# Transformer layer: windowed attention, gated linear recurrence, output projection, gated feed-forward

A Trainium2 kernel in raw Bass, and a series of changes to it. Each change is traced through the code, then its result is given.

The kernel runs one layer on 1024 tokens: normalized projections, attention in 128-token chunks, a four-head gated recurrence, an output projection with residual, and a gated feed-forward block. A Python function `schedule()` builds one list of steps, and each engine walks that list in order and executes the step kinds it handles. Dense matmuls split both operands into high and low parts and sum three products in PSUM; the projection groups and the first 32 out groups rotate over banks 0 to 2, while attention and recurrence use banks 3 to 7. SBUF buffers sit at fixed offsets and are reused between heads, and named semaphores with running counts order every producer against its readers and every reader against the next writer.

## The inputs

The reference program's inputs, by name, type and shape:

~~~text
x: float32 [1, 1024, 1024]
norm1_gain: float32 [1, 1024]
w_in: float32 [1, 1024, 2816]
hgrn_lb_logits: float32 [2, 512]
hgrn_out_gain: float32 [1, 128]
q_norm_gain: float32 [1, 64]
k_norm_gain: float32 [1, 64]
attn_sinks: float32 [1, 8]
w_out: float32 [1, 1024, 1024]
norm2_gain: float32 [1, 1024]
w_ffn_gate: float32 [1, 1024, 2816]
w_ffn_up: float32 [1, 1024, 2816]
w_ffn_down: float32 [1, 2816, 1024]
~~~

## The kernel

This version passes the check below. Parts that the changes do not touch are left out, as marked.

~~~python
from contextlib import ExitStack
import concourse.bass as bass
from concourse import mybir
ALU = mybir.AluOpType
ACT = mybir.ActivationFunctionType
AX = mybir.AxisListType
F32 = mybir.dt.float32
F32R = mybir.dt.float32r
BF16 = mybir.dt.bfloat16
I8 = mybir.dt.int8
P = 128
D = 1024
T = 1024
KT = D // P
HALF = 512
NH = 4
NC = T // P
HD = 64
AH, KVH = 8, 2
GRP = AH // KVH
VW = (NH * P + KVH * HD) // 2
F = 2816
FT = F // P
EPS = 1e-6
TINY = 1e-18
NEG = -1e30
LEVELS = 7
KB = 1024
N_PROJ = 5 + 3 * NH
N_UNITS = N_PROJ + 9
V_FIRST = 5
LAG = 3
H0_EXTRA = 6
OC_EXTRA = 4
OUT_EARLY = 12
def schedule():
    def proj(tiles):
        return [("P", 2 * u + half, part) for u in tiles for half in range(2) for part in range(4)]
    def tile(hd, j):
        return 5 + 3 * hd + j
    def out(group):
        parts = (2, 2, 1)[group]
        return [("O", 16 * group + g, part) for g in range(16) for part in range(parts)]
    def weights_after(d):
        if d[0] == "P" and d[1] % 2 == 1 and d[2] == 3:
            return d[1] // 2 + 2
        if d[0] == "O" and d[1] < 32 and d[1] % 4 == 3 and d[2] == 1:
            return N_PROJ + d[1] // 4 + 2
        return N_UNITS
    def mix(dense, steps, lead=0):
        res, k, n = [], 0, len(dense) - lead
        for seen, d in enumerate(dense, 1):
            res.append(d)
            if weights_after(d) < N_UNITS:
                res.append(("W", weights_after(d)))
            while k < len(steps) and seen >= lead and k * n <= (seen - lead) * len(steps):
                res += steps[k]
                k += 1
        for s in steps[k:]:
            res += s
        return res
    dense = [d for hh in range(NH) for j in range(3) for d in proj([tile(hh, j)])]
    dense[-8:] = [("P", 2 * N_PROJ - 2 + half, part) for part in range(4) for half in range(2)]
    n_p = len(dense)
    dense += out(0) + out(1)
    taken = [0]
    def take(n):
        taken[0] += n
        return dense[taken[0] - n:taken[0]]
    order = [("W", 0), ("W", 1)]
    order += [("V", n, t) for n in range(2) for t in range(NC) if (n, t) > (0, V_FIRST)]
    for u in range(5):
        order += mix(proj([u]), [[("AM", u - 1)], [("AN", u - 1)]] if u else [], lead=3)
        order += [("AS", u)]
    order += mix(take(4), [[("AM", 4)], [("AN", 4)]], lead=2)
    units = 2 * NC
    steps = []
    for i in range(units + LAG + 1):
        steps.append([s for s in (("PV", i - LAG - 1), ("TR", i - LAG), ("SC", i), ("SE", i - 1), ("SN", i - 2))
                      if 0 <= s[1] < units])
    order += mix(take(20), steps[:units + LAG], lead=1)
    order += [("H1", 0)]
    steps = [steps[units + LAG], [("HK", 0)], [("HQ", 0)], [("HS", 0)], [("H2", 0)], [("LV", 0, 0)],
             [("KT", 0), ("KE", 0)], [("LV", 0, 1)]]
    order += mix(take(8 + H0_EXTRA), steps)
    for h in range(NH):
        last = h == NH - 1
        steps = []
        for lv in range(LEVELS + 1):
            steps.append([("LM", h, lv)] + ([("LV", h, lv + 2)] if lv + 2 < LEVELS else []))
        if h:
            steps[1] += [("OM", h - 1)]
            steps[2] += [("ON", h - 1)]
        if last:
            steps[3] += [("FD", 1), ("FD", 0), ("MS", 6)]
            order += mix(take(n_p + 32 - taken[0]), steps)
            order += [("FD", 2), ("FD", 3), ("F", 0)]
            steps = [[("OC", h, c)] for c in range(NC)] + [[("OS", h)], [("OM", h)], [("ON", h)], [("MS", 7)]]
            steps[2] += [("F", 1)]
            steps[5] += [("F", 2)]
            order += mix(take(len(dense) - taken[0]), steps)
        else:
            if h == NH - 2:
                order += mix(take(n_p - taken[0]), steps[:6])
                order += [("MS", 0), ("MS", 1)] + steps[6] + [("MS", 2), ("MS", 3)] + steps[7]
            else:
                order += mix(take(24 * (h + 2) - taken[0]), steps)
            order += [("H1", h + 1)]
            steps = [[("OC", h, c)] for c in range(NC)] + [[("OS", h)]]
            steps[0] += [("HK", h + 1)]
            steps[1] += [("HQ", h + 1)]
            steps[3] += [("HS", h + 1)]
            steps[4] += [("H2", h + 1)]
            steps[5] += [("LV", h + 1, 0)]
            steps[7] += [("KT", h + 1)]
            steps[8] += [("KE", h + 1), ("LV", h + 1, 1)]
            if h == NH - 2:
                steps[6] += [("MS", 4)]
                steps[8] += [("MS", 5)]
                order += mix(take(OUT_EARLY), steps)
            else:
                order += mix(take(8 + OC_EXTRA), steps, lead=1)
    order += [("FD", 4), ("FD", 5)] + [("O", 32 + g, 0) for g in range(4)]
    for m in range(KT):
        order += [("N2", m)]
        order += [("O", 36 + 2 * m + half, 0) for half in range(2) if m < KT - 2]
    order += [("F", 3), ("F", 4), ("F", 5)]
    return order
def build(nc, xT, wv, wproj, wo_a, wo_b, wo_c, wg, wu, wd, gain1, gain2, lbl, ogain, qgain, kgain, sinks, yT):
    ctx = ExitStack()
    with ctx:
        used = {}
        def at(name, kb, shape, dt=F32):
            return nc.alloc_sbuf_tensor_at(name, shape, dt, offset=16640 + int(kb * KB))
        def sem(name):
            return ctx.enter_context(nc.semaphore(name))
# ... lines 137 to 142 left out
        S = at("S", 5.5, [P, 2, P])
# ... lines 144 to 181 left out
        K = at("K", 147, [P, T])
        Q = at("Q", 151, [P, T])
        B = at("B", 155, [P, T])
        DD = [at("D0", 159, [P, T]), at("D1", 163, [P, T])]
        M = [at("M0", 167, [P, T]), at("M1", 171, [P, T])]
        A = at("A", 175, [P, T])
        X0 = at("X0", 179, [P, T])
        KDT = at("KDT", 183, [P, NC, P])
# ... lines 190 to 192 left out
        def qi(hh):
            return rec[:, hh + 1, :] if hh < NH - 1 else X0[:, :]
        def on_tmp(hh):
            return (X0, X0, rawf, M[0])[hh]
# ... lines 197 to 208 left out
        ps = ctx.enter_context(nc.psum_tensor("ps", [P, 8, HALF], F32))
# ... lines 210 to 225 left out
        s_scm, s_masked, s_amx, s_anm, s_asn = (sem("scores"), sem("scores_masked"), sem("row_max"),
                                                sem("row_nmax"), sem("sink_arg"))
        s_exp, s_den, s_rden, s_prob = sem("att_exp"), sem("att_den"), sem("att_rden"), sem("probs")
        s_tr, s_pte0, s_pte1 = sem("probs_t"), sem("probs_t_prev_evac"), sem("probs_t_cur_evac")
        s_pv, s_attev = sem("att_out"), sem("att_out_evac")
        s_sig, s_kq, s_lnf, s_scan, s_gm = sem("sigmoids"), sem("k_and_q"), sem("log_f"), sem("decay_sums"), sem("swish_g")
        s_eb, s_qi, s_d2, s_e2, s_kd = sem("exp_b"), sem("qi"), sem("tail_sum"), sem("exp_tail"), sem("kd")
        s_kt, s_kte = sem("kd_t"), sem("kd_t_evac")
        s_lvs, s_lve, s_lvm, s_lmm, s_cp = sem("lv_sub"), sem("lv_exp"), sem("lv_mul"), sem("lv_product"), sem("lv_kept")
        s_kv, s_oc, s_st, s_oev = sem("state_product"), sem("chunk_output"), sem("state"), sem("o_evac")
        s_osq, s_oss, s_oln, s_ors, s_on1, s_on = (sem("o_square"), sem("o_sum"), sem("o_ln"), sem("o_rstd"),
                                                   sem("o_normed"), sem("o_done"))
        s_mhi, s_mlo = sem("mix_hi"), sem("mix_lo")
        s_omm, s_oadd = sem("out_group"), sem("out_added")
        s_nsq, s_nacc, s_nss, s_nln, s_nrs = (sem("n2_square"), sem("n2_added"), sem("n2_sum"), sem("n2_ln"),
                                              sem("n2_rstd"))
        s_u2hi, s_u2lo = sem("u2_hi"), sem("u2_lo")
        s_fraw = [sem(f"fraw{p}_in") for p in range(6)]
        s_fhi, s_flo = sem("ffn_w_hi"), sem("ffn_w_lo")
        s_gsc, s_gr = sem("gate_scaled"), sem("silu_scaled")
        s_fmm, s_silu, s_hid, s_hhi, s_hlo = (sem("gate_up_group"), sem("gate_silu"), sem("hidden"),
                                              sem("hidden_hi"), sem("hidden_lo"))
        s_dmm, s_dadd = sem("down_group"), sem("down_added")
        s_out = sem("y_out")
        order = schedule()
        N_CONST = 6
        VP = KT * VW // 2
        def nk(i):
            return P if i < 2 else 2 * P
        def tr_count(i):
            return i + 1 if i < 2 else 2 * i
        def unit_used(u):
            return (s_pmm, 2 * (u + 1)) if u < N_PROJ else (s_omm, 4 * (u - N_PROJ + 1))
        def out_bank(g):
            return (2 * N_PROJ + g) % 3 if g < 32 else (0, 1, 2, 7)[g % 4]
        def ffn_bank(first, p, half):
            return ((3, 4), (5, 6), (0, 1), (2, 7))[p][half] if first else 2 * p + half
        block = ctx.enter_context(nc.Block())
        @block.sync
        def _(sp):
            xv = xT.rearrange("(k p) t -> k p t", p=P)
            sp.dma_start(g1, gain1).then_inc(s_g1, 16)
            for k in range(KT):
                sp.dma_start(x[:, k, :], xv[k, :, :]).then_inc(s_x[k], 16)
                if k < 2:
                    sp.dma_start(vraw[:, k * VP:(k + 1) * VP], wv[0, :, k * VP:(k + 1) * VP]).then_inc(s_vraw[k], 16)
            for dst, src in ((g2, gain2), (lb_in, lbl), (og, ogain), (sink, sinks), (qg, qgain), (kg, kgain)):
                sp.dma_start(dst, src).then_inc(s_const, 16)
            for step in order:
                if step[0] == "W":
                    u = step[1]
                    if u >= 2:
                        sp.wait_ge(s_wlo, u - 1)
                    if u < N_PROJ:
                        src = wproj[u, :, :]
                    elif u < N_PROJ + 4:
                        src = wo_a[u - N_PROJ, :, :]
                    elif u < N_PROJ + 8:
                        src = wo_b[u - N_PROJ - 4, :, :]
                    else:
                        src = wo_c
# ... lines 287 to 292 left out
                if step == ("MS", 0):
                    sp.wait_ge(s_pmm, 2 * N_PROJ)
                    for k in range(KT):
                        sp.dma_start(h[:, k, :], xv[k, :, :]).then_inc(s_x[k], 16)
                if step[0] == "FD":
                    p = step[1]
                    sp.wait_ge(*((s_on, 3), (s_kq, 8), (s_lmm, 64), (s_lmm, 64), (s_oc, 32), (s_on, 4))[p])
                    sp.dma_start(fraw[p][:, :], (wg[0], wu[0], wg[1], wu[1], wd[0], wd[1])[p]).then_inc(s_fraw[p], 16)
            with sp.Fori(0, FT // 2 - 1) as i:
# ... lines 302 to 313 left out
        def _(pool):
            n0 = [0]
            def step0(ins):
                n0[0] += 1
                ins.then_inc(s_pool0, 1)
                pool.wait_ge(s_pool0, n0[0])
# ... lines 320 to 338 left out
            for lv in range(LEVELS):
                L = 1 << lv
# ... lines 341 to 352 left out
            for step in order:
# ... lines 354 to 361 left out
                elif step[0] == "H2":
                    hh = step[1]
                    pool.wait_ge(s_eb, 2 * hh + 1)
                    pool.wait_ge(s_kq, 2 * hh + 2)
                    if hh == NH - 1:
                        pool.wait_ge(s_on, 2)
                    nc.gpsimd.tensor_tensor(qi(hh), Q[:, :], DD[0][:, :], ALU.mult).then_inc(s_qi, 1)
                elif step[0] == "LV":
                    _, hh, lv = step
                    L = 1 << lv
# ... lines 372 to 395 left out
        def _(act):
# ... lines 397 to 421 left out
            def value_out(g):
                n, t = g // NC, g % NC
                act.wait_ge(s_vmm, g + 1)
                nc.scalar.activation(v[:, t, n * VW:(n + 1) * VW], ps[:, g % 8, 0:VW], ACT.Copy,
                                     scale=rtok[:, t:t + 1]).then_inc(s_vev, 1)
            for g in range(V_FIRST + 1):
                value_out(g)
            for step in order:
                kind = step[0]
                if kind == "W":
                    u = step[1]
                    act.wait_ge(s_wraw[u % 2], 16 * (u // 2 + 1))
                    if u >= 2:
                        act.wait_ge(*unit_used(u - 2))
                    n = 6 * P if N_PROJ + 4 <= u < N_PROJ + 8 else 8 * P
                    nc.scalar.activation(whi[u % 2][:, 0:n], wraw[u % 2][:, 0:n], ACT.Copy).then_inc(s_whi, 1)
                    if u == 1:
# ... lines 439 to 448 left out
                elif kind == "AN":
                    i = step[1]
                    act.wait_ge(s_ass, 2 * i + 2)
                    if i:
                        act.wait_ge(s_an, i)
                    nc.scalar.activation(ars[:, :], ps[:, 3:5, :], ACT.Ln, scale=1.0 / HD, bias=eps)\
                        .then_inc(s_aln, 1)
                    act.wait_ge(s_aln, i + 1)
                    nc.scalar.activation(ars[:, :], ars[:, :], ACT.Exp, scale=-0.5).then_inc(s_ars, 1)
                elif kind == "SE":
                    i = step[1]
                    r, n_keys = i % 3, nk(i)
                    act.wait_ge(s_anm, i + 1)
                    for j in range(GRP):
                        nc.scalar.activation(sc[:, r, j, 0:n_keys], sc[:, r, j, 0:n_keys], ACT.Exp,
                                             bias=nmax[:, 4 * r + j:4 * r + j + 1],
                                             accum_out=rsum[:, 4 * r + j:4 * r + j + 1]).then_inc(s_exp, 1)
                    act.wait_ge(s_asn, i + 1)
                    nc.scalar.activation(esink[:, 4 * r:4 * r + 4], esink[:, 4 * r:4 * r + 4], ACT.Exp)\
                        .then_inc(s_exp, 1)
                elif kind == "TR":
                    i = step[1]
                    if i >= 2:
                        act.wait_ge(s_tr, tr_count(i) - 1)
                        act.wait_ge(s_pv, i)
                        nc.scalar.activation(pT[:, 0, :], ps[:, 5, :], ACT.Copy).then_inc(s_pte0, 1)
                elif kind == "PV":
                    i = step[1]
                    if i % 2 == 1:
                        n = i // 2
                        act.wait_ge(s_pv, i + 1)
                        nc.scalar.activation(att[:, :, n * P:(n + 1) * P],
                                             ps[:, 7, :].rearrange("p (i q) -> p i q", q=P), ACT.Copy)\
                            .then_inc(s_attev, 1)
                elif kind == "H1":
                    hh = step[1]
                    act.wait_ge(s_pev, 2 * (5 + 3 * hh + 3))
# ... lines 486 to 496 left out
                elif kind == "H2":
# ... lines 498 to 501 left out
                    if hh >= 2:
                        act.wait_ge(s_st, NC * (hh - 1))
                    nc.scalar.activation(ebt[:, 8 * (hh % 2):8 * (hh % 2) + 8], B[:, P - 1:T:P], ACT.Exp)\
                        .then_inc(s_eb, 1)
                    act.wait_ge(s_d2, hh + 1)
                    nc.scalar.activation(DD[1][:, :], DD[1][:, :], ACT.Exp).then_inc(s_e2, 1)
                elif kind == "KE":
                    hh = step[1]
                    for x2 in range(2):
                        act.wait_ge(s_kt, 2 * hh + x2 + 1)
                        if hh and not x2:
                            act.wait_ge(s_oc, NC * hh)
                        nc.scalar.activation(KDT[:, 4 * x2:4 * x2 + 4, :], ps[:, 3 + x2, :], ACT.Copy)\
                            .then_inc(s_kte, 1)
                elif kind == "LV":
                    _, hh, lv = step
                    L = 1 << lv
# ... lines 519 to 522 left out
                elif kind == "OC":
                    _, hh, c = step
                    if c % 4 == 3:
                        x2 = c // 4
                        act.wait_ge(s_oc, NC * hh + c + 1)
                        nc.scalar.activation(rec[:, hh, x2 * HALF:(x2 + 1) * HALF], ps[:, 5 + x2, :], ACT.Copy)\
                            .then_inc(s_oev, 1)
                elif kind == "OS":
                    hh = step[1]
                    act.wait_ge(s_oev, 2 * hh + 2)
                    if hh:
                        act.wait_ge(*((s_on1, hh), (s_kq, 2 * NH - 1), (s_lmm, 16 * NH))[hh - 1])
                    nc.scalar.activation(on_tmp(hh)[:, :], rec[:, hh, :], ACT.Square).then_inc(s_osq, 1)
                elif kind == "ON":
# ... lines 537 to 542 left out
                elif kind == "MS":
                    i = step[1]
                    if i < 4:
                        act.wait_ge(*((s_ufree, i + 1) if i < 3 else (s_pmm, 2 * N_PROJ)))
                        dst, src = mhi0[:, i, :], att[:, i, :]
                    else:
# ... lines 549 to 553 left out
                elif kind == "N2":
                    m = step[1]
                    act.wait_ge(s_oadd, 32 + 2 * m + 2)
                    nc.scalar.activation(u2hi[:, m, :], h[:, m, :], ACT.Copy, scale=g2[:, m:m + 1])\
                        .then_inc(s_u2hi, 1)
# ... lines 559 to 562 left out
                elif kind == "F":
                    p = step[1]
                    act.wait_ge(s_fraw[p], 16)
                    act.wait_ge(*((s_on, 3), (s_lmm, 64), (s_lmm, 64), (s_oc, 32), (s_on, 4), (s_omm, 48))[p])
                    nc.scalar.activation(fhi[p][:, :], fraw[p][:, :], ACT.Copy).then_inc(s_fhi, 1)
            act.wait_ge(s_nss, 2)
# ... lines 569 to 593 left out
        def _(pe):
            def three(out, whi_, wlo_, xhi_, xlo_, first, last):
                nc.tensor.matmul(out, whi_, xhi_, start=first, stop=False)
                nc.tensor.matmul(out, whi_, xlo_, start=False, stop=False)
                return nc.tensor.matmul(out, wlo_, xhi_, start=False, stop=last)
            def value_part(g, k):
                n, t = g // NC, g % NC
                tok, w = slice(t * P, (t + 1) * P), slice(k * VW, (k + 1) * VW)
                return three(ps[:, g % 8, 0:VW], uhi[:, k, tok], ulo[:, k, tok], vhi[n][:, w], vlo[n][:, w],
                             k == 0, k == KT - 1)
# ... lines 604 to 613 left out
            for half in range(2):
                nc.tensor.matmul(ps[:, 6 + half, :], ones[:, :], sq[:, 0, half * HALF:(half + 1) * HALF],
                                 start=True, stop=True).then_inc(s_ss, 1)
            for k in range(KT):
                mm = value_part(V_FIRST, k)
# ... lines 619 to 625 left out
            for step in order:
# ... lines 627 to 639 left out
                elif kind == "P":
                    _, g, part = step
                    u, half = g // 2, g % 2
                    if part == 0:
                        pe.wait_ge(*((s_vev, NC + g + 1) if g < 3 else (s_pev, g - 2)))
                        pe.wait_ge(s_wlo, u + 1)
                    for k in (part, part + 4) if u == N_PROJ - 1 else (2 * part, 2 * part + 1):
                        w = slice(k * P, (k + 1) * P)
                        t = slice(half * HALF, (half + 1) * HALF)
                        mm = three(ps[:, g % 3, :], whi[u % 2][:, w], wlo[u % 2][:, w], uhi[:, k, t],
                                   ulo[:, k, t], k == 0, k == KT - 1)
                    if u == N_PROJ - 1 and half and part < 3:
                        mm.then_inc(s_ufree, 1)
                    if part == 3:
                        mm.then_inc(s_pmm, 1)
                elif kind == "O":
                    _, g, part = step
                    grp, m, half = g // 16, g % 16 // 2, g % 2
                    u = N_PROJ + g // 4 if grp < 2 else N_UNITS - 1
                    n_k = (4, 3, 1)[grp]
                    if part == 0:
                        if g < 3:
                            pe.wait_ge(s_pev, 2 * N_PROJ + g - 2)
                        elif g < 35:
                            pe.wait_ge(s_oadd, g - 2)
                        elif g == 35:
                            pe.wait_ge(s_st, NH * NC)
                        else:
                            pe.wait_ge(s_oadd, g - 3)
                        pe.wait_ge(s_wlo, u + 1)
                    for k in range(2 * part, min(2 * part + 2, n_k)):
                        if g % 16 == 0:
                            pe.wait_ge(s_mlo, (0, 4, 7)[grp] + k + 1)
                        w0 = m * P if grp == 2 else (m % 2 * n_k + k) * P
                        w, t = slice(w0, w0 + P), slice(half * HALF, (half + 1) * HALF)
                        mhi, mlo = ((mhi0[:, k, t], mlo0[:, k, t]) if grp == 0 else
                                    (mhi1[:, k, t], mlo1[:, k, t]) if grp == 1 else (mhi3[:, t], mlo3[:, t]))
                        mm = three(ps[:, out_bank(g), :], whi[u % 2][:, w], wlo[u % 2][:, w], mhi, mlo,
# ... lines 678 to 680 left out
                elif kind == "AM":
# ... lines 682 to 688 left out
                    for half in range(2):
                        nc.tensor.matmul(ps[:, 3 + half, :], blk[:, :], asq[:, i % 2, half * HALF:(half + 1) * HALF],
                                         start=True, stop=True).then_inc(s_ass, 1)
                elif kind == "SC":
                    i = step[1]
                    n, g = i // 2, i % 2
# ... lines 695 to 704 left out
                elif kind == "TR":
                    i = step[1]
                    pe.wait_ge(s_prob, i + 1)
                    for b in range(nk(i) // P):
                        cur = b == nk(i) // P - 1
                        if cur and i:
                            pe.wait_ge(s_pte1, i)
                        if not cur and i > 2:
                            pe.wait_ge(s_pte0, i - 2)
                        for j in range(GRP):
                            mm = nc.tensor.transpose(ps[:, 6 if cur else 5, j * P:(j + 1) * P],
                                                     sc[:, i % 3, j, b * P:(b + 1) * P], ident[:, :])
                        mm.then_inc(s_tr, 1)
                elif kind == "PV":
                    i = step[1]
                    n, g = i // 2, i % 2
                    if g == 0 and n:
                        pe.wait_ge(s_attev, n)
                    if n:
                        pe.wait_ge(s_pte0, i - 1)
                    pe.wait_ge(s_pte1, i + 1)
                    out = ps[HD * g:HD * g + HD, 7, :]
                    vc = slice(NH * P + HD * g, NH * P + HD * g + HD)
                    if n:
                        nc.tensor.matmul(out, v[:, n - 1, vc], pT[:, 0, :], start=True, stop=False)
                    nc.tensor.matmul(out, v[:, n, vc], pT[:, 1, :], start=(n == 0), stop=True).then_inc(s_pv, 1)
                elif kind == "KT":
                    hh = step[1]
                    pe.wait_ge(s_kd, hh + 1)
                    if hh:
                        pe.wait_ge(s_cp, 16 * hh)
                        pe.wait_ge(s_st, NC * hh)
                    for c in range(NC):
                        mm = nc.tensor.transpose(ps[:, 3 + c // 4, (c % 4) * P:(c % 4 + 1) * P],
                                                 DD[1][:, c * P:(c + 1) * P], ident[:, :])
                        if c % 4 == 3:
                            mm.then_inc(s_kt, 1)
                elif kind == "LM":
                    _, hh, lv = step
                    if lv < LEVELS:
                        pe.wait_ge(s_lvm, 2 * (7 * hh + lv + 1))
# ... lines 746 to 750 left out
                    for c in range(NC):
                        done = 2 * (8 * hh + lv - 1) + c // 4 + 1
                        if c % 4 == 0 and lv:
                            pe.wait_ge(s_cp, done)
                        cs = slice(c * P, (c + 1) * P)
                        mm = nc.tensor.matmul(ps[:, 3 + c // 4, (c % 4) * P:(c % 4 + 1) * P], lhs[:, cs], rhs[:, cs],
                                              start=True, stop=True)
                        if c % 4 == 3:
                            mm.then_inc(s_lmm, 1)
                elif kind == "OC":
                    _, hh, c = step
                    if c == 0:
                        pe.wait_ge(s_cp, 16 * (hh + 1))
                        pe.wait_ge(s_qi, hh + 1)
                        pe.wait_ge(*((s_oln, hh) if hh else (s_attev, NC)))
                    if c > 1:
                        pe.wait_ge(s_st, NC * hh + c - 1)
                    cs = slice(c * P, (c + 1) * P)
                    vh = v[:, c, hh * P:(hh + 1) * P]
                    out = ps[:, 5 + c // 4, (c % 4) * P:(c % 4 + 1) * P]
                    nc.tensor.matmul(ps[:, (7, 4)[c % 2], 0:P], KDT[:, c, :], vh, start=True, stop=True)\
                        .then_inc(s_kv, 1)
                    mm = nc.tensor.matmul(out, vh, A[:, cs], start=True, stop=(c == 0))
                    if c:
                        pe.wait_ge(s_st, NC * hh + c)
                        mm = nc.tensor.matmul(out, S[:, c % 2, :], qi(hh)[:, cs], start=False, stop=True)
                    mm.then_inc(s_oc, 1)
                elif kind == "OM":
                    hh = step[1]
                    pe.wait_ge(s_osq, hh + 1)
                    for half in range(2):
                        nc.tensor.matmul(ps[:, 5 + half, :], ones[:, :],
                                         on_tmp(hh)[:, half * HALF:(half + 1) * HALF],
                                         start=True, stop=True).then_inc(s_oss, 1)
                elif kind == "N2":
                    m = step[1]
                    pe.wait_ge(s_u2lo, m + 1)
                    for p in range(2):
                        if m == 0:
                            pe.wait_ge(s_flo, p + 1)
                        for half in range(2):
                            w, t = slice(m * P, (m + 1) * P), slice(half * HALF, (half + 1) * HALF)
                            mm = three(ps[:, ffn_bank(True, p, half), :], fhi[p][:, w], flo[p][:, w],
                                       u2hi[:, m, t], u2lo[:, m, t], m == 0, m == KT - 1)
                            if m == KT - 1:
                                mm.then_inc(s_fmm, 1)
            def ffn(i, first):
                for p in range(2 if first else 0, 4):
                    pe.wait_ge(s_flo, 6 * i + (p + 1))
                    for half in range(2):
                        t = slice(half * HALF, (half + 1) * HALF)
                        if first:
                            pe.wait_ge(*((s_oadd, 48) if p == 2 else (s_nln, half + 1)))
                        elif p < 2:
                            pe.wait_ge(s_dadd, 16 * i + (2 * p + half - 3))
# ... lines 806 to 812 left out
                        if first and p == 2 and half == 0:
                            pe.wait_ge(s_nacc, KT - 1)
                            for x2 in range(2):
                                nc.tensor.matmul(ps[:, (2, 7)[x2], :], ones[:, :], nacc[:, x2 * HALF:(x2 + 1) * HALF],
                                                 start=True, stop=True).then_inc(s_nss, 1)
                for q in range(4):
                    for j in range(2):
# ... lines 820 to 836 left out
        def _(dve):
            def ffn_weights_lo(p, n):
                dve.wait_ge(s_fhi, n)
                nc.vector.tensor_tensor(flo[p][:, :], fraw[p][:, :], fhi[p][:, :].bitcast(F32), ALU.subtract)\
                    .then_inc(s_flo, 1)
            def value_weights_lo(n, i):
                c = slice(i * VP, (i + 1) * VP)
                dve.wait_ge(s_vhi, 2 * n + i + 1)
                nc.vector.tensor_tensor(vlo[n][:, c], vraw[:, c], vhi[n][:, c].bitcast(F32), ALU.subtract)\
                    .then_inc(s_vlo, 1)
# ... lines 847 to 861 left out
            for step in order:
# ... lines 863 to 880 left out
                elif kind == "P" and step[2] == 3:
# ... lines 882 to 885 left out
                    if g == 0:
                        dve.wait_ge(s_rs, 1)
                    if u < 5:
                        dst = kq[:, u, cols]
                    else:
                        hh, j = divmod(u - 5, 3)
                        dst = (rawf, rawq, rawg[hh % 2])[j][:, cols]
                        if j == 0 and hh:
                            dve.wait_ge(s_lnf, hh)
                        if j < 2 and hh:
                            dve.wait_ge(s_kq, 2 * hh - 1 + j)
                    nc.vector.tensor_tensor(dst, ps[:, g % 3, :], rs[:, cols], ALU.mult).then_inc(s_pev, 1)
                elif kind == "O" and step[2] == (1, 1, 0)[step[1] // 16]:
                    g = step[1]
                    m, half = g % 16 // 2, g % 2
                    dve.wait_ge(s_omm, g + 1)
                    if g < 16:
                        dve.wait_ge(s_x[m], 32)
                    else:
                        dve.wait_ge(s_oadd, g - 15)
                    hv = h[:, m, half * HALF:(half + 1) * HALF]
                    nc.vector.tensor_tensor(hv, ps[:, out_bank(g), :], hv, ALU.add).then_inc(s_oadd, 1)
                elif kind == "AN":
                    i = step[1]
                    dve.wait_ge(s_ars, i + 1)
                    nc.vector.scalar_tensor_tensor(kq[:, i, :], kq[:, i, :], qg if i else kg, ars[:, :],
                                                   ALU.mult, ALU.mult).then_inc(s_an, 1)
                elif kind == "SC":
                    i = step[1]
                    r, g, n_keys = i % 3, i % 2, nk(i)
# ... lines 916 to 925 left out
                    nm = nmax[:, 4 * r:4 * r + 4]
                    nc.vector.tensor_reduce(nm, sv, AX.X, ALU.max, negate=True).then_inc(s_amx, 1)
                    dve.wait_ge(s_amx, i + 1)
                    nc.vector.tensor_tensor(nm, nm, nsink[:, GRP * g:GRP * g + GRP], ALU.min).then_inc(s_anm, 1)
# ... lines 930 to 951 left out
                elif kind == "HK":
# ... lines 953 to 956 left out
                    nc.vector.tensor_scalar(K[:, :], rawf[:, :], nomlb[:, hh:hh + 1], omlb[:, hh:hh + 1],
                                            ALU.mult, ALU.add).then_inc(s_kq, 1)
                elif kind == "HQ":
                    hh = step[1]
                    dve.wait_ge(s_sig, 3 * hh + 2)
                    nc.vector.scalar_tensor_tensor(Q[:, :], rawq[:, :], P ** -0.5, DD[1][:, :], ALU.mult, ALU.mult)\
                        .then_inc(s_kq, 1)
                elif kind == "HS":
                    hh = step[1]
# ... lines 966 to 968 left out
                elif kind == "H2":
                    hh = step[1]
                    dve.wait_ge(s_scan, hh + 1)
                    dve.wait_ge(s_kq, 2 * hh + 2)
                    bc = B[:, :].rearrange("p (c t) -> p c t", t=P)
                    dv = DD[1][:, :].rearrange("p (c t) -> p c t", t=P)
# ... lines 975 to 978 left out
                elif kind == "LV":
                    _, hh, lv = step
                    L = 1 << lv
# ... lines 982 to 988 left out
                elif kind == "LM":
                    _, hh, lv = step
                    for x2 in range(2):
                        dve.wait_ge(s_lmm, 2 * (8 * hh + lv) + x2 + 1)
                        if lv == 0 and x2 == 0:
                            dve.wait_ge(*((s_oc, NC * hh) if hh else (s_setup, 2)))
                        if lv:
                            dve.wait_ge(s_cp, 2 * (8 * hh + lv - 1) + x2 + 1)
                        av = A[:, x2 * HALF:(x2 + 1) * HALF].rearrange("p (c t) -> p c t", t=P)
                        nc.vector.copy_predicated(av, lmask[:, lv, :].unsqueeze(1).broadcast_to([P, 4, P]),
                                                  ps[:, 3 + x2, :].rearrange("p (c t) -> p c t", t=P))\
                            .then_inc(s_cp, 1)
                elif kind == "OC":
                    _, hh, c = step
                    dve.wait_ge(s_kv, NC * hh + c + 1)
                    st = ps[:, (7, 4)[c % 2], 0:P]
                    if c:
                        dve.wait_ge(s_st, NC * hh + c)
                        nc.vector.scalar_tensor_tensor(S[:, (c + 1) % 2, :], S[:, c % 2, :], ebt[:, 8 * (hh % 2) + c:8 * (hh % 2) + c + 1], st,
                                                       ALU.mult, ALU.add).then_inc(s_st, 1)
                    else:
                        dve.wait_ge(s_eb, 2 * hh + 2)
                        nc.vector.tensor_copy(S[:, 1, :], st).then_inc(s_st, 1)
                elif kind == "ON":
                    hh = step[1]
# ... lines 1014 to 1074 left out
def kernel(x, norm1_gain, w_in, hgrn_lb_logits, hgrn_out_gain, q_norm_gain, k_norm_gain, attn_sinks, w_out,
# ... lines 1076 to 1079 left out
    def tiles(w):
        k, n = w.shape
        return w.reshape(k // P, P, n // P, P).transpose(2, 1, 0, 3).reshape(n // P, P, k)
# ... lines 1083 to 1098 left out
    def pairs(rows):
        k = rows.shape[0]
        return tiles(rows).reshape(4, 2, P, k).transpose(0, 2, 1, 3).reshape(4, P, 2 * k)
# ... lines 1102 to 1122 left out
    args = [nc.dram_tensor(n, a.shape, mybir.dt.from_np(a.dtype), kind="ExternalInput").ap()
            for n, a in arrays.items()]
    y = nc.dram_tensor("yT", (D, T), F32, kind="ExternalOutput").ap()
# ... lines 1126 to 1129 left out
~~~

## The check

Each version is built for the chip and then run in the instruction-level simulator with its race detector on. The run must end, and the outputs must be finite and agree with the reference within bounds. A version can fail by a data race (a PSUM bank conflict among them), a semaphore race, a deadlock, NaN or inf, wrong values, a read of memory that it has not written, or a refusal by the build. The simulator fills memory that was never written with NaN and refuses most reads of bytes that still belong to an earlier tile.

## Change 1, to the kernel above

~~~diff
--- before.py
+++ after.py
@@ -30,7 +30,6 @@
 N_UNITS = N_PROJ + 9
 V_FIRST = 5
 LAG = 3
-H0_EXTRA = 6
 OC_EXTRA = 4
 OUT_EARLY = 12
 def schedule():
@@ -76,13 +75,12 @@
     units = 2 * NC
     steps = []
     for i in range(units + LAG + 1):
-        steps.append([s for s in (("PV", i - LAG - 1), ("TR", i - LAG), ("SC", i), ("SE", i - 1), ("SN", i - 2))
+        steps.append([s for s in (("PV", i - LAG - 1), ("TR", i - LAG), ("SC", i), ("SN", i - 1))
                       if 0 <= s[1] < units])
-    order += mix(take(20), steps[:units + LAG], lead=1)
-    order += [("H1", 0)]
-    steps = [steps[units + LAG], [("HK", 0)], [("HQ", 0)], [("HS", 0)], [("H2", 0)], [("LV", 0, 0)],
-             [("KT", 0), ("KE", 0)], [("LV", 0, 1)]]
-    order += mix(take(8 + H0_EXTRA), steps)
+    order += mix(take(20), steps[:units + 1], lead=1)
+    order += [("H1", 0)] + steps[units + 1] + [("HK", 0)] + steps[units + 2] + [("HQ", 0)]
+    order += mix(take(8 + OC_EXTRA), steps[units + 3:] + [[("HS", 0)], [("H2", 0)], [("LV", 0, 0)], [("KT", 0), ("KE", 0)],
+                                               [("LV", 0, 1)]], lead=2)
     for h in range(NH):
         last = h == NH - 1
         steps = []
@@ -120,10 +118,10 @@
                 order += mix(take(OUT_EARLY), steps)
             else:
                 order += mix(take(8 + OC_EXTRA), steps, lead=1)
-    order += [("FD", 4), ("FD", 5)] + [("O", 32 + g, 0) for g in range(4)]
+    order += [("FD", 4), ("FD", 5)] + [("O", 32 + g, 0) for g in range(2)]
     for m in range(KT):
+        order += [("O", 34 + 2 * m + half, 0) for half in range(2) if m < KT - 1]
         order += [("N2", m)]
-        order += [("O", 36 + 2 * m + half, 0) for half in range(2) if m < KT - 2]
     order += [("F", 3), ("F", 4), ("F", 5)]
     return order
 def build(nc, xT, wv, wproj, wo_a, wo_b, wo_c, wg, wu, wd, gain1, gain2, lbl, ogain, qgain, kgain, sinks, yT):
@@ -232,7 +230,7 @@
         s_eb, s_qi, s_d2, s_e2, s_kd = sem("exp_b"), sem("qi"), sem("tail_sum"), sem("exp_tail"), sem("kd")
         s_kt, s_kte = sem("kd_t"), sem("kd_t_evac")
         s_lvs, s_lve, s_lvm, s_lmm, s_cp = sem("lv_sub"), sem("lv_exp"), sem("lv_mul"), sem("lv_product"), sem("lv_kept")
-        s_kv, s_oc, s_st, s_oev = sem("state_product"), sem("chunk_output"), sem("state"), sem("o_evac")
+        s_oc, s_st, s_oev = sem("chunk_products"), sem("state"), sem("o_evac")
         s_osq, s_oss, s_oln, s_ors, s_on1, s_on = (sem("o_square"), sem("o_sum"), sem("o_ln"), sem("o_rstd"),
                                                    sem("o_normed"), sem("o_done"))
         s_mhi, s_mlo = sem("mix_hi"), sem("mix_lo")
@@ -257,7 +255,7 @@
         def unit_used(u):
             return (s_pmm, 2 * (u + 1)) if u < N_PROJ else (s_omm, 4 * (u - N_PROJ + 1))
         def out_bank(g):
-            return (2 * N_PROJ + g) % 3 if g < 32 else (0, 1, 2, 7)[g % 4]
+            return (2 * N_PROJ + g) % 3 if g < 32 else g % 2
         def ffn_bank(first, p, half):
             return ((3, 4), (5, 6), (0, 1), (2, 7))[p][half] if first else 2 * p + half
         block = ctx.enter_context(nc.Block())
@@ -455,7 +453,7 @@
                         .then_inc(s_aln, 1)
                     act.wait_ge(s_aln, i + 1)
                     nc.scalar.activation(ars[:, :], ars[:, :], ACT.Exp, scale=-0.5).then_inc(s_ars, 1)
-                elif kind == "SE":
+                elif kind == "SC":
                     i = step[1]
                     r, n_keys = i % 3, nk(i)
                     act.wait_ge(s_anm, i + 1)
@@ -660,12 +658,10 @@
                     if part == 0:
                         if g < 3:
                             pe.wait_ge(s_pev, 2 * N_PROJ + g - 2)
-                        elif g < 35:
+                        elif g < 32:
                             pe.wait_ge(s_oadd, g - 2)
-                        elif g == 35:
-                            pe.wait_ge(s_st, NH * NC)
                         else:
-                            pe.wait_ge(s_oadd, g - 3)
+                            pe.wait_ge(s_oadd, g - 2 if g < 34 else g - 1)
                         pe.wait_ge(s_wlo, u + 1)
                     for k in range(2 * part, min(2 * part + 2, n_k)):
                         if g % 16 == 0:
@@ -733,7 +729,6 @@
                     pe.wait_ge(s_kd, hh + 1)
                     if hh:
                         pe.wait_ge(s_cp, 16 * hh)
-                        pe.wait_ge(s_st, NC * hh)
                     for c in range(NC):
                         mm = nc.tensor.transpose(ps[:, 3 + c // 4, (c % 4) * P:(c % 4 + 1) * P],
                                                  DD[1][:, c * P:(c + 1) * P], ident[:, :])
@@ -763,16 +758,14 @@
                         pe.wait_ge(s_cp, 16 * (hh + 1))
                         pe.wait_ge(s_qi, hh + 1)
                         pe.wait_ge(*((s_oln, hh) if hh else (s_attev, NC)))
-                    if c > 1:
-                        pe.wait_ge(s_st, NC * hh + c - 1)
+                    if c or hh:
+                        pe.wait_ge(s_st, NC * hh + c)
                     cs = slice(c * P, (c + 1) * P)
                     vh = v[:, c, hh * P:(hh + 1) * P]
                     out = ps[:, 5 + c // 4, (c % 4) * P:(c % 4 + 1) * P]
-                    nc.tensor.matmul(ps[:, (7, 4)[c % 2], 0:P], KDT[:, c, :], vh, start=True, stop=True)\
-                        .then_inc(s_kv, 1)
+                    nc.tensor.matmul(ps[:, 7, (c % 4) * P:(c % 4 + 1) * P], KDT[:, c, :], vh, start=True, stop=True)
                     mm = nc.tensor.matmul(out, vh, A[:, cs], start=True, stop=(c == 0))
                     if c:
-                        pe.wait_ge(s_st, NC * hh + c)
                         mm = nc.tensor.matmul(out, S[:, c % 2, :], qi(hh)[:, cs], start=False, stop=True)
                     mm.then_inc(s_oc, 1)
                 elif kind == "OM":
@@ -892,8 +885,6 @@
                         dst = (rawf, rawq, rawg[hh % 2])[j][:, cols]
                         if j == 0 and hh:
                             dve.wait_ge(s_lnf, hh)
-                        if j < 2 and hh:
-                            dve.wait_ge(s_kq, 2 * hh - 1 + j)
                     nc.vector.tensor_tensor(dst, ps[:, g % 3, :], rs[:, cols], ALU.mult).then_inc(s_pev, 1)
                 elif kind == "O" and step[2] == (1, 1, 0)[step[1] // 16]:
                     g = step[1]
@@ -1000,8 +991,8 @@
                             .then_inc(s_cp, 1)
                 elif kind == "OC":
                     _, hh, c = step
-                    dve.wait_ge(s_kv, NC * hh + c + 1)
-                    st = ps[:, (7, 4)[c % 2], 0:P]
+                    dve.wait_ge(s_oc, NC * hh + c + 1)
+                    st = ps[:, 7, (c % 4) * P:(c % 4 + 1) * P]
                     if c:
                         dve.wait_ge(s_st, NC * hh + c)
                         nc.vector.scalar_tensor_tensor(S[:, (c + 1) % 2, :], S[:, c % 2, :], ebt[:, 8 * (hh % 2) + c:8 * (hh % 2) + c + 1], st,
~~~

The change folds the SE step into SC, reorders the schedule, puts state products in bank 7 under s_oc, alternates late out groups between two banks and drops the s_kq wait at projection evacuation. Two things are to be checked: whether HK and HQ have read rawf and rawq before the next head's evacuation overwrites them, and whether each bank 7 product is consumed before PE next writes that bank.

HK reads all of `rawf`, and the instruction that reads it raises `s_kq` alone. At head 0, `mix` places OC(0,0) and HK(1) after the first of 12 dense entries, and OC(0,1) and HQ(1) after the third. The fourth entry closes group 22, unit 11, `tile(2, 0)`, so DVE writes `rawf[:, 0:512]` there.

Before that write, PE's OC(0,1) waited for `s_st` 1, which is DVE's copy in OC(0,0), just ahead of HK(1). `dve.wait_ge(s_lnf, hh)` asks for 2 of another count. DVE's H2(1), which waits for `s_kq` 4, stands two entries later. No wait carries HK(1)'s increment, the third of `s_kq`, to the write, so read and overwrite race. The Trainium skill's PSUM page calls VectorE's queue strict FIFO, and two DVE instructions lie between, so on a chip the read would most likely come first; the detector requires a semaphore.

Bank 7 is ordered: PE waits for `s_st` at `NC * hh + c` before chunk c's product (for the very first product it waits for `s_attev` instead), and DVE reads it after `s_oc`.

Verdict: it fails with a data race.

Result: the version failed with a data race.

~~~text
RaceCondition: Single-core race (core 0)
WRITE(rawf_98) without proper synchronization with prior op READ(rawf_98) which is DVE instruction #275, but this WRITE is only synchronized with DVE instructions through #274.
Prior Instruction I-5140 : DVE TensorScalarPtr wait:S[lv_product]>=16 out=[dt.float32@K_88_set:[[1024, 128], [1, 1024]]] in=[dt.float32@rawf_98_set:[[1024, 128], [1, 1024]], dt.float32@small_56_set+45:[[120, 128], [1, 1]], dt.float32@small_56_set+41:[[120, 128], [1, 1]]] op0=AluOpType.mult reverse0=False op1=AluOpType.add reverse1=False apply_transpose=False is_tensor_scalar_addr=False is_scalar_tensor_tensor=False is_tensor_tensor_scan=False negate_second_output=False  update:S[k_and_q]++1
[cut]
~~~

## Change 2, to the kernel above

~~~diff
--- before.py
+++ after.py
@@ -30,7 +30,6 @@
 N_UNITS = N_PROJ + 9
 V_FIRST = 5
 LAG = 3
-H0_EXTRA = 6
 OC_EXTRA = 4
 OUT_EARLY = 12
 def schedule():
@@ -76,13 +75,12 @@
     units = 2 * NC
     steps = []
     for i in range(units + LAG + 1):
-        steps.append([s for s in (("PV", i - LAG - 1), ("TR", i - LAG), ("SC", i), ("SE", i - 1), ("SN", i - 2))
+        steps.append([s for s in (("PV", i - LAG - 1), ("TR", i - LAG), ("SC", i), ("SN", i - 1))
                       if 0 <= s[1] < units])
-    order += mix(take(20), steps[:units + LAG], lead=1)
-    order += [("H1", 0)]
-    steps = [steps[units + LAG], [("HK", 0)], [("HQ", 0)], [("HS", 0)], [("H2", 0)], [("LV", 0, 0)],
-             [("KT", 0), ("KE", 0)], [("LV", 0, 1)]]
-    order += mix(take(8 + H0_EXTRA), steps)
+    order += mix(take(20), steps[:units + 1], lead=1)
+    order += [("H1", 0)] + steps[units + 1] + [("HK", 0)] + steps[units + 2] + [("HQ", 0)]
+    order += mix(take(8 + OC_EXTRA), steps[units + 3:] + [[("HS", 0)], [("H2", 0)], [("LV", 0, 0)], [("KT", 0), ("KE", 0)],
+                                               [("LV", 0, 1)]], lead=2)
     for h in range(NH):
         last = h == NH - 1
         steps = []
@@ -120,10 +118,10 @@
                 order += mix(take(OUT_EARLY), steps)
             else:
                 order += mix(take(8 + OC_EXTRA), steps, lead=1)
-    order += [("FD", 4), ("FD", 5)] + [("O", 32 + g, 0) for g in range(4)]
+    order += [("FD", 4), ("FD", 5)] + [("O", 32 + g, 0) for g in range(2)]
     for m in range(KT):
+        order += [("O", 34 + 2 * m + half, 0) for half in range(2) if m < KT - 1]
         order += [("N2", m)]
-        order += [("O", 36 + 2 * m + half, 0) for half in range(2) if m < KT - 2]
     order += [("F", 3), ("F", 4), ("F", 5)]
     return order
 def build(nc, xT, wv, wproj, wo_a, wo_b, wo_c, wg, wu, wd, gain1, gain2, lbl, ogain, qgain, kgain, sinks, yT):
@@ -232,7 +230,7 @@
         s_eb, s_qi, s_d2, s_e2, s_kd = sem("exp_b"), sem("qi"), sem("tail_sum"), sem("exp_tail"), sem("kd")
         s_kt, s_kte = sem("kd_t"), sem("kd_t_evac")
         s_lvs, s_lve, s_lvm, s_lmm, s_cp = sem("lv_sub"), sem("lv_exp"), sem("lv_mul"), sem("lv_product"), sem("lv_kept")
-        s_kv, s_oc, s_st, s_oev = sem("state_product"), sem("chunk_output"), sem("state"), sem("o_evac")
+        s_oc, s_st, s_oev = sem("chunk_products"), sem("state"), sem("o_evac")
         s_osq, s_oss, s_oln, s_ors, s_on1, s_on = (sem("o_square"), sem("o_sum"), sem("o_ln"), sem("o_rstd"),
                                                    sem("o_normed"), sem("o_done"))
         s_mhi, s_mlo = sem("mix_hi"), sem("mix_lo")
@@ -257,7 +255,7 @@
         def unit_used(u):
             return (s_pmm, 2 * (u + 1)) if u < N_PROJ else (s_omm, 4 * (u - N_PROJ + 1))
         def out_bank(g):
-            return (2 * N_PROJ + g) % 3 if g < 32 else (0, 1, 2, 7)[g % 4]
+            return (2 * N_PROJ + g) % 3 if g < 32 else g % 2
         def ffn_bank(first, p, half):
             return ((3, 4), (5, 6), (0, 1), (2, 7))[p][half] if first else 2 * p + half
         block = ctx.enter_context(nc.Block())
@@ -455,7 +453,7 @@
                         .then_inc(s_aln, 1)
                     act.wait_ge(s_aln, i + 1)
                     nc.scalar.activation(ars[:, :], ars[:, :], ACT.Exp, scale=-0.5).then_inc(s_ars, 1)
-                elif kind == "SE":
+                elif kind == "SC":
                     i = step[1]
                     r, n_keys = i % 3, nk(i)
                     act.wait_ge(s_anm, i + 1)
@@ -660,12 +658,10 @@
                     if part == 0:
                         if g < 3:
                             pe.wait_ge(s_pev, 2 * N_PROJ + g - 2)
-                        elif g < 35:
+                        elif g < 32:
                             pe.wait_ge(s_oadd, g - 2)
-                        elif g == 35:
-                            pe.wait_ge(s_st, NH * NC)
                         else:
-                            pe.wait_ge(s_oadd, g - 3)
+                            pe.wait_ge(s_oadd, g - 2 if g < 34 else g - 1)
                         pe.wait_ge(s_wlo, u + 1)
                     for k in range(2 * part, min(2 * part + 2, n_k)):
                         if g % 16 == 0:
@@ -733,7 +729,6 @@
                     pe.wait_ge(s_kd, hh + 1)
                     if hh:
                         pe.wait_ge(s_cp, 16 * hh)
-                        pe.wait_ge(s_st, NC * hh)
                     for c in range(NC):
                         mm = nc.tensor.transpose(ps[:, 3 + c // 4, (c % 4) * P:(c % 4 + 1) * P],
                                                  DD[1][:, c * P:(c + 1) * P], ident[:, :])
@@ -763,16 +758,14 @@
                         pe.wait_ge(s_cp, 16 * (hh + 1))
                         pe.wait_ge(s_qi, hh + 1)
                         pe.wait_ge(*((s_oln, hh) if hh else (s_attev, NC)))
-                    if c > 1:
-                        pe.wait_ge(s_st, NC * hh + c - 1)
+                    if c or hh:
+                        pe.wait_ge(s_st, NC * hh + c)
                     cs = slice(c * P, (c + 1) * P)
                     vh = v[:, c, hh * P:(hh + 1) * P]
                     out = ps[:, 5 + c // 4, (c % 4) * P:(c % 4 + 1) * P]
-                    nc.tensor.matmul(ps[:, (7, 4)[c % 2], 0:P], KDT[:, c, :], vh, start=True, stop=True)\
-                        .then_inc(s_kv, 1)
+                    nc.tensor.matmul(ps[:, 7, (c % 4) * P:(c % 4 + 1) * P], KDT[:, c, :], vh, start=True, stop=True)
                     mm = nc.tensor.matmul(out, vh, A[:, cs], start=True, stop=(c == 0))
                     if c:
-                        pe.wait_ge(s_st, NC * hh + c)
                         mm = nc.tensor.matmul(out, S[:, c % 2, :], qi(hh)[:, cs], start=False, stop=True)
                     mm.then_inc(s_oc, 1)
                 elif kind == "OM":
@@ -1000,8 +993,8 @@
                             .then_inc(s_cp, 1)
                 elif kind == "OC":
                     _, hh, c = step
-                    dve.wait_ge(s_kv, NC * hh + c + 1)
-                    st = ps[:, (7, 4)[c % 2], 0:P]
+                    dve.wait_ge(s_oc, NC * hh + c + 1)
+                    st = ps[:, 7, (c % 4) * P:(c % 4 + 1) * P]
                     if c:
                         dve.wait_ge(s_st, NC * hh + c)
                         nc.vector.scalar_tensor_tensor(S[:, (c + 1) % 2, :], S[:, c % 2, :], ebt[:, 8 * (hh % 2) + c:8 * (hh % 2) + c + 1], st,
~~~

The change folds the SE step into SC, reorders the schedule, moves all state products into bank 7 with s_oc replacing s_kv, and alternates late out groups between two banks. Two things are to be checked: whether the s_oc and s_st waits keep PE and DVE apart on bank 7, and whether the s_oadd waits ensure a bank from out_bank is read before its next group writes it.

In step OC, PE waits for `s_st` at `NC * hh + c`, writes the state product into bank 7, and puts `mm.then_inc(s_oc, 1)` on the step's last matmul. The Trainium skill's TensorE page says matmuls complete in program order, so `s_oc` at `NC * hh + c + 1` covers that product. DVE waits for exactly this count, reads bank 7 and raises `s_st`. PE therefore enters bank 7 for chunk c only after every earlier product was read, and the engines alternate. The very first step skips `s_st` but waits for `s_attev` 8, ACT's last attention copy from bank 7. KT's banks 3 and 4 now hold no state product.

Groups 3 to 31 reuse the bank of group g-3 and wait for g-2 adds. Groups 32 and 33 take banks 0 and 1, last used by 29 and 30, and wait for 30 and 31 adds. From 34 on, group g reuses the bank of g-2 and waits for g-1 adds, the last being g-2. DVE adds in group order, so each count names the needed read.

Verdict: it passes the check.

Result: the version passed the check.

## Change 3, on top of change 2

~~~diff
--- before.py
+++ after.py
@@ -30,8 +30,10 @@
 N_UNITS = N_PROJ + 9
 V_FIRST = 5
 LAG = 3
+H0_EXTRA = 6
 OC_EXTRA = 4
-OUT_EARLY = 12
+OUT_EARLY = 14
+TAIL = 2
 def schedule():
     def proj(tiles):
         return [("P", 2 * u + half, part) for u in tiles for half in range(2) for part in range(4)]
@@ -75,12 +77,13 @@
     units = 2 * NC
     steps = []
     for i in range(units + LAG + 1):
-        steps.append([s for s in (("PV", i - LAG - 1), ("TR", i - LAG), ("SC", i), ("SN", i - 1))
+        steps.append([s for s in (("PV", i - LAG - 1), ("TR", i - LAG), ("SN", i - 2), ("SC", i), ("SE", i - 1))
                       if 0 <= s[1] < units])
-    order += mix(take(20), steps[:units + 1], lead=1)
-    order += [("H1", 0)] + steps[units + 1] + [("HK", 0)] + steps[units + 2] + [("HQ", 0)]
-    order += mix(take(8 + OC_EXTRA), steps[units + 3:] + [[("HS", 0)], [("H2", 0)], [("LV", 0, 0)], [("KT", 0), ("KE", 0)],
-                                               [("LV", 0, 1)]], lead=2)
+    order += mix(take(20), steps[:units + LAG], lead=1)
+    order += [("H1", 0)]
+    steps = [steps[units + LAG], [("HK", 0)], [("HQ", 0)], [("HS", 0)], [("H2", 0)], [("LV", 0, 0)],
+             [("KT", 0), ("KE", 0)], [("LV", 0, 1)]]
+    order += mix(take(8 + H0_EXTRA), steps)
     for h in range(NH):
         last = h == NH - 1
         steps = []
~~~

The change lists SE again in the attention schedule, places SN two units behind SC, restores H0_EXTRA, raises OUT_EARLY to 14 and adds TAIL. Two things are to be checked: whether ACT, by the step kinds it handles, runs each unit's exponentials exactly once and before its SN, and whether HK and HQ precede the evacuations into rawf and rawq that wait on s_kq.

In the version it starts from, the exponentials stand under ACT's `elif kind == "SC":`. List i names SC(i) once for each of 16 units, so ACT runs them once per unit; an SE entry does not match that branch. SN(u) appears in list u+2, after SC(u) in list u. On DVE, SN(u) precedes SC(u+2) but follows SC(u), which supplies the `s_anm` count u+1 that ACT awaits, so no circle forms. TR(u) follows one list later and waits for `s_prob` u+1. Lists 0 to 18 hold SN 0 to 15, and list 19 holds PV(15).

With 14 entries and 8 steps, HK(0) comes after entry 2 and HQ(0) after entry 4. Groups 16 and 18 close at entries 4 and 12 and wait for `s_kq` 1 and 2. At 38 entries, `24 * (h + 2) - taken[0]` gives 10, reaching 48. For the next two heads HK and HQ come after entries 1 and 3 of 12, and the writes close at 4 and 12, waiting for counts 3 and 4, then 5 and 6. Each count precedes its wait.

Verdict: it passes the check.

Result: the version passed the check.

## Change 4, on top of change 2

~~~diff
--- before.py
+++ after.py
@@ -230,7 +230,7 @@
         s_eb, s_qi, s_d2, s_e2, s_kd = sem("exp_b"), sem("qi"), sem("tail_sum"), sem("exp_tail"), sem("kd")
         s_kt, s_kte = sem("kd_t"), sem("kd_t_evac")
         s_lvs, s_lve, s_lvm, s_lmm, s_cp = sem("lv_sub"), sem("lv_exp"), sem("lv_mul"), sem("lv_product"), sem("lv_kept")
-        s_oc, s_st, s_oev = sem("chunk_products"), sem("state"), sem("o_evac")
+        s_kv, s_oc, s_st, s_oev = sem("state_product"), sem("chunk_output"), sem("state"), sem("o_evac")
         s_osq, s_oss, s_oln, s_ors, s_on1, s_on = (sem("o_square"), sem("o_sum"), sem("o_ln"), sem("o_rstd"),
                                                    sem("o_normed"), sem("o_done"))
         s_mhi, s_mlo = sem("mix_hi"), sem("mix_lo")
@@ -247,7 +247,9 @@
         s_out = sem("y_out")
         order = schedule()
         N_CONST = 6
-        VP = KT * VW // 2
+        NVP = 4
+        KV = KT // NVP
+        VP = KV * VW
         def nk(i):
             return P if i < 2 else 2 * P
         def tr_count(i):
@@ -255,7 +257,7 @@
         def unit_used(u):
             return (s_pmm, 2 * (u + 1)) if u < N_PROJ else (s_omm, 4 * (u - N_PROJ + 1))
         def out_bank(g):
-            return (2 * N_PROJ + g) % 3 if g < 32 else g % 2
+            return (2 * N_PROJ + g) % 3 if g < 32 else (0, 1, 2, 7)[g % 4]
         def ffn_bank(first, p, half):
             return ((3, 4), (5, 6), (0, 1), (2, 7))[p][half] if first else 2 * p + half
         block = ctx.enter_context(nc.Block())
~~~

The change redefines VP through NVP = 4 as two k-tiles per piece, declares s_kv, and spreads out groups from 32 on over banks 0, 1, 2 and 7. Two things are to be checked: whether the pieces loaded into vraw and split into vhi and vlo cover all the columns value_part reads, and whether DVE has read the last state product before group 35 writes bank 7.

`VW` is (4·128 + 2·64)/2 = 320, so each half of the value weights spans 8·320 = 2560 columns. With `KV = KT // NVP` equal to 2, `VP` is 640. The load still sits under `if k < 2:` and copies `k * VP` to `(k + 1) * VP`, so `vraw` receives columns 0 to 1279. The split keeps two pieces per half as well: `dve.wait_ge(s_vhi, 2 * n + i + 1)` numbers them two to each n, and `slice(i * VP, (i + 1) * VP)` ends piece 1 at column 1279. `value_part` reads `vhi[n][:, w]` at `k * VW` for all 8 values of k; k = 4 asks for columns 1280 to 1599 of `vhi[0]`, which nothing filled. The semaphore counts are still met, so PE proceeds and reads unwritten memory.

At the other place, group 35 takes bank 7 and waits for 34 adds. The adds of groups 32 and 33 stand behind OC(3,7) on VectorE's queue, which the Trainium skill's PSUM page calls strict FIFO, so the last state product was read. The value products come first in the kernel and stop it there.

Verdict: it reads memory that it has not written, or goes out of bounds.

Result: the version read memory that it had not written, or went out of bounds.

~~~text
RuntimeError: Attempt to read data for sbuf tensor vhi0_79 (id: 36) accessed memory that's uninitialized
~~~
